# Token gating rewritten with bf16 one-hots and a three-piece split of the gate weights

A Trainium2 kernel in raw Bass, reviewed for correctness before it was run.

## The reference

~~~python
import math
import jax, jax.numpy as jnp
from jax import lax
import numpy as np
D_MODEL = 1024
BATCH = 1
SEQ = 512
DEPTH = 1
DEC_BATCH = 8
DEC_SEQ = 1
PAST_LEN = 4096
PAGE_SIZE = 128
D_MIX = D_MODEL
C_CONV = D_MIX // 2
C_SSM = D_MIX - C_CONV
CONV_WIDTH = 31
SSM_GROUP = 16
SSM_GROUPS = C_SSM // SSM_GROUP
SSM_STATE = 64
PEER_HEADS = 8
N_KEYS = 128
N_EXPERTS = N_KEYS * N_KEYS
PEER_TOPK = 16
D_KEY = 128
PEER_BLOCK = 128
EPS = 1e-6
DT_MIN = 1e-3
DT_MAX = 1e-1
kernel_name = "hybrid_conv_s5_peer_adaln_step"
def rms_norm(x, g):
    x32 = x.astype(jnp.float32)
    y = x32 * lax.rsqrt(jnp.mean(x32 * x32, axis=-1, keepdims=True) + EPS)
    return (y * g.astype(jnp.float32)).astype(x.dtype)
def layer_norm(x, g, b):
    x32 = x.astype(jnp.float32)
    xc = x32 - jnp.mean(x32, axis=-1, keepdims=True)
    y = xc * lax.rsqrt(jnp.mean(xc * xc, axis=-1, keepdims=True) + EPS)
    return (y * g.astype(jnp.float32) + b.astype(jnp.float32)).astype(x.dtype)
def ada_mod(c, w, b):
    return jax.nn.silu(c) @ w + b
def modulate(h, shift, scale):
    return h * (1.0 + scale[:, None, :]) + shift[:, None, :]
def causal_depthwise_conv(h, buf, w, b):
    full = jnp.concatenate([buf.astype(h.dtype), h], axis=1)
    out = lax.conv_general_dilated(
        full, w[:, None, :].astype(h.dtype), window_strides=(1,), padding='VALID',
        dimension_numbers=('NWC', 'WIO', 'NWC'), feature_group_count=h.shape[-1])
    return out + b.astype(h.dtype), full[:, -(CONV_WIDTH - 1):]
def ssm_discretize(lam_re, lam_im, log_dt, b_re, b_im):
    lr = lam_re.astype(jnp.float32)
    li = lam_im.astype(jnp.float32)
    dt = jnp.exp(log_dt.astype(jnp.float32))[:, None]
    mag = jnp.exp(lr * dt)
    ang = li * dt
    ar = mag * jnp.cos(ang)
    ai = mag * jnp.sin(ang)
    den = lr * lr + li * li
    cr = ((ar - 1.0) * lr + ai * li) / den
    ci = (ai * lr - (ar - 1.0) * li) / den
    br = b_re.astype(jnp.float32)
    bi = b_im.astype(jnp.float32)
    bbar_re = cr[..., None] * br - ci[..., None] * bi
    bbar_im = cr[..., None] * bi + ci[..., None] * br
    return ar, ai, bbar_re, bbar_im
def _ssm_combine(e1, e2):
    a1r, a1i, b1r, b1i = e1
    a2r, a2i, b2r, b2i = e2
    return (a1r * a2r - a1i * a2i,
            a1r * a2i + a1i * a2r,
            a2r * b1r - a2i * b1i + b2r,
            a2r * b1i + a2i * b1r + b2i)
def s5_mixer(u, h0_re, h0_im, lam_re, lam_im, log_dt, b_re, b_im, c_re, c_im, d_skip, w_glu):
    bsz, seqlen, _ = u.shape
    u32 = u.astype(jnp.float32)
    ug = u32.reshape(bsz, seqlen, SSM_GROUPS, SSM_GROUP)
    ar, ai, bbr, bbi = ssm_discretize(lam_re, lam_im, log_dt, b_re, b_im)
    xr = jnp.einsum('blgp,gnp->blgn', ug, bbr)
    xi = jnp.einsum('blgp,gnp->blgn', ug, bbi)
    h0r = h0_re.astype(jnp.float32)
    h0i = h0_im.astype(jnp.float32)
    xr = xr.at[:, 0].add(ar * h0r - ai * h0i)
    xi = xi.at[:, 0].add(ar * h0i + ai * h0r)
    arb = jnp.broadcast_to(ar, xr.shape)
    aib = jnp.broadcast_to(ai, xr.shape)
    _, _, hr, hi = lax.associative_scan(_ssm_combine, (arb, aib, xr, xi), axis=1)
    y = (jnp.einsum('blgn,gpn->blgp', hr, c_re.astype(jnp.float32))
         - jnp.einsum('blgn,gpn->blgp', hi, c_im.astype(jnp.float32)))
    y = y.reshape(bsz, seqlen, C_SSM) + d_skip.astype(jnp.float32) * u32
    z = jax.nn.gelu(y)
    out = z * jax.nn.sigmoid(z @ w_glu.astype(jnp.float32))
    return out.astype(u.dtype), hr[:, -1], hi[:, -1]
def peer_ffn(h, w_q, keys, u_tab, v_tab):
    bsz, seqlen, dm = h.shape
    t = bsz * seqlen
    x = h.reshape(t, dm)
    q = (x @ w_q).astype(jnp.float32).reshape(t, PEER_HEADS, 2, D_KEY // 2)
    s = jnp.einsum('thsk,hsnk->thsn', q, keys.astype(jnp.float32))
    s1, i1 = lax.top_k(s[:, :, 0], PEER_TOPK)
    s2, i2 = lax.top_k(s[:, :, 1], PEER_TOPK)
    cand_s = (s1[..., :, None] + s2[..., None, :]).reshape(t, PEER_HEADS, PEER_TOPK * PEER_TOPK)
    cand_i = (i1[..., :, None] * N_KEYS + i2[..., None, :]).reshape(t, PEER_HEADS, PEER_TOPK * PEER_TOPK)
    top_s, pos = lax.top_k(cand_s, PEER_TOPK)
    idx = jnp.take_along_axis(cand_i, pos, axis=-1)
    g = jax.nn.softmax(top_s, axis=-1)
    nsel = PEER_HEADS * PEER_TOPK
    idx = idx.reshape(t, nsel)
    g = g.reshape(t, nsel).astype(h.dtype)
    pad = (-t) % PEER_BLOCK
    nb = (t + pad) // PEER_BLOCK
    xp = jnp.pad(x, ((0, pad), (0, 0))).reshape(nb, PEER_BLOCK, dm)
    ip = jnp.pad(idx, ((0, pad), (0, 0))).reshape(nb, PEER_BLOCK, nsel)
    gp = jnp.pad(g, ((0, pad), (0, 0))).reshape(nb, PEER_BLOCK, nsel)
    def block(args):
        xb, ib, gb = args
        ub = jnp.take(u_tab, ib, axis=0)
        vb = jnp.take(v_tab, ib, axis=0)
        act = jax.nn.gelu(jnp.einsum('tkd,td->tk', ub, xb))
        return jnp.einsum('tk,tkd->td', gb * act, vb)
    out = lax.map(block, (xp, ip, gp))
    return out.reshape(nb * PEER_BLOCK, dm)[:t].reshape(bsz, seqlen, dm)
def trunk_layer(x, c, conv_buf, h0_re, h0_im, lp):
    (norm1_g, norm2_g, w_ada, b_ada, w_in, conv_w, conv_b, conv_ln_g, conv_ln_b,
     lam_re, lam_im, log_dt, b_re, b_im, c_re, c_im, d_skip, w_glu, w_out,
     peer_w_q, peer_keys, peer_u, peer_v) = lp
    sh1, sc1, g1, sh2, sc2, g2 = jnp.split(ada_mod(c, w_ada, b_ada), 6, axis=-1)
    h = modulate(rms_norm(x, norm1_g), sh1, sc1)
    z = h @ w_in
    a = z[..., :C_CONV]
    gate = z[..., C_CONV:2 * C_CONV]
    u = z[..., 2 * C_CONV:]
    hc = a * jax.nn.sigmoid(gate)
    hc, new_buf = causal_depthwise_conv(hc, conv_buf, conv_w, conv_b)
    hc = jax.nn.silu(layer_norm(hc, conv_ln_g, conv_ln_b))
    hs, hT_re, hT_im = s5_mixer(u, h0_re, h0_im, lam_re, lam_im, log_dt, b_re, b_im,
                                c_re, c_im, d_skip, w_glu)
    mix = jnp.concatenate([hc, hs.astype(hc.dtype)], axis=-1) @ w_out
    x = x + g1[:, None, :] * mix
    h2 = modulate(rms_norm(x, norm2_g), sh2, sc2)
    x = x + g2[:, None, :] * peer_ffn(h2, peer_w_q, peer_keys, peer_u, peer_v)
    return x, new_buf, hT_re, hT_im
def setup_inputs(seed: int = 0) -> dict:
    key = jax.random.key(seed)
    ks = list(jax.random.split(key, 40))
    f32 = jnp.float32
    def nrm(k, shape, scale):
        return jax.random.normal(k, shape, f32) * scale
    n_idx = jnp.arange(SSM_STATE, dtype=f32)
    lam_re = -0.5 + nrm(ks[0], (DEPTH, SSM_GROUPS, SSM_STATE), 0.01)
    lam_im = math.pi * n_idx[None, None, :] + nrm(ks[1], (DEPTH, SSM_GROUPS, SSM_STATE), 0.01)
    log_dt = jax.random.uniform(ks[2], (DEPTH, SSM_GROUPS), f32, math.log(DT_MIN), math.log(DT_MAX))
    return {
        "x_prompt": nrm(ks[3], (BATCH, SEQ, D_MODEL), 1.0),
        "x_sample": nrm(ks[4], (DEC_BATCH, DEC_SEQ, D_MODEL), 1.0),
        "state_conv": nrm(ks[5], (DEPTH, DEC_BATCH, CONV_WIDTH - 1, C_CONV), 0.5),
        "state_ssm_re": nrm(ks[6], (DEPTH, DEC_BATCH, SSM_GROUPS, SSM_STATE), 0.1),
        "state_ssm_im": nrm(ks[7], (DEPTH, DEC_BATCH, SSM_GROUPS, SSM_STATE), 0.1),
        "c_prompt": nrm(ks[8], (BATCH, D_MODEL), 1.0),
        "c_sample": nrm(ks[9], (DEC_BATCH, D_MODEL), 1.0),
        "norm1_g": 1.0 + nrm(ks[10], (DEPTH, D_MODEL), 0.02),
        "norm2_g": 1.0 + nrm(ks[11], (DEPTH, D_MODEL), 0.02),
        "w_ada": nrm(ks[12], (DEPTH, D_MODEL, 6 * D_MODEL), 0.5 * D_MODEL ** -0.5),
        "b_ada": nrm(ks[13], (DEPTH, 6 * D_MODEL), 0.01),
        "w_in": nrm(ks[14], (DEPTH, D_MODEL, 2 * C_CONV + C_SSM), D_MODEL ** -0.5),
        "conv_w": nrm(ks[15], (DEPTH, CONV_WIDTH, C_CONV), CONV_WIDTH ** -0.5),
        "conv_b": nrm(ks[16], (DEPTH, C_CONV), 0.01),
        "conv_ln_g": 1.0 + nrm(ks[17], (DEPTH, C_CONV), 0.02),
        "conv_ln_b": nrm(ks[18], (DEPTH, C_CONV), 0.01),
        "ssm_lambda_re": lam_re,
        "ssm_lambda_im": lam_im,
        "ssm_log_dt": log_dt,
        "ssm_b_re": nrm(ks[19], (DEPTH, SSM_GROUPS, SSM_STATE, SSM_GROUP), (2 * SSM_GROUP) ** -0.5),
        "ssm_b_im": nrm(ks[20], (DEPTH, SSM_GROUPS, SSM_STATE, SSM_GROUP), (2 * SSM_GROUP) ** -0.5),
        "ssm_c_re": nrm(ks[21], (DEPTH, SSM_GROUPS, SSM_GROUP, SSM_STATE), SSM_STATE ** -0.5),
        "ssm_c_im": nrm(ks[22], (DEPTH, SSM_GROUPS, SSM_GROUP, SSM_STATE), SSM_STATE ** -0.5),
        "ssm_d": nrm(ks[23], (DEPTH, C_SSM), 1.0),
        "ssm_w_glu": nrm(ks[24], (DEPTH, C_SSM, C_SSM), C_SSM ** -0.5),
        "w_out": nrm(ks[25], (DEPTH, D_MIX, D_MODEL), D_MIX ** -0.5),
        "peer_w_q": nrm(ks[26], (DEPTH, D_MODEL, PEER_HEADS * D_KEY), D_MODEL ** -0.5),
        "peer_keys": nrm(ks[27], (DEPTH, PEER_HEADS, 2, N_KEYS, D_KEY // 2), (D_KEY // 2) ** -0.5),
        "peer_u": nrm(ks[28], (DEPTH, N_EXPERTS, D_MODEL), D_MODEL ** -0.5),
        "peer_v": nrm(ks[29], (DEPTH, N_EXPERTS, D_MODEL), PEER_HEADS ** -0.5),
        "final_norm_g": 1.0 + nrm(ks[30], (D_MODEL,), 0.02),
        "w_ada_final": nrm(ks[31], (D_MODEL, 2 * D_MODEL), 0.5 * D_MODEL ** -0.5),
        "b_ada_final": nrm(ks[32], (2 * D_MODEL,), 0.01),
    }
def reference(x_prompt, x_sample, state_conv, state_ssm_re, state_ssm_im, c_prompt, c_sample,
              norm1_g, norm2_g, w_ada, b_ada, w_in, conv_w, conv_b, conv_ln_g, conv_ln_b,
              ssm_lambda_re, ssm_lambda_im, ssm_log_dt, ssm_b_re, ssm_b_im, ssm_c_re, ssm_c_im,
              ssm_d, ssm_w_glu, w_out, peer_w_q, peer_keys, peer_u, peer_v,
              final_norm_g, w_ada_final, b_ada_final):
    def run(x, c, conv_bufs, h_re, h_im):
        new_conv, new_re, new_im = [], [], []
        for l in range(DEPTH):
            lp = (norm1_g[l], norm2_g[l], w_ada[l], b_ada[l], w_in[l], conv_w[l], conv_b[l],
                  conv_ln_g[l], conv_ln_b[l], ssm_lambda_re[l], ssm_lambda_im[l], ssm_log_dt[l],
                  ssm_b_re[l], ssm_b_im[l], ssm_c_re[l], ssm_c_im[l], ssm_d[l], ssm_w_glu[l],
                  w_out[l], peer_w_q[l], peer_keys[l], peer_u[l], peer_v[l])
            x, nb, nr, ni = trunk_layer(x, c, conv_bufs[l], h_re[l], h_im[l], lp)
            new_conv.append(nb)
            new_re.append(nr)
            new_im.append(ni)
        shift, scale = jnp.split(ada_mod(c, w_ada_final, b_ada_final), 2, axis=-1)
        y = modulate(rms_norm(x, final_norm_g), shift, scale)
        return y, jnp.stack(new_conv), jnp.stack(new_re), jnp.stack(new_im)
    bp = x_prompt.shape[0]
    zero_conv = jnp.zeros((DEPTH, bp, CONV_WIDTH - 1, C_CONV), x_prompt.dtype)
    zero_h = jnp.zeros((DEPTH, bp, SSM_GROUPS, SSM_STATE), jnp.float32)
    y_prompt, conv_p, re_p, im_p = run(x_prompt, c_prompt, zero_conv, zero_h, zero_h)
    y_sample, conv_s, re_s, im_s = run(x_sample, c_sample, state_conv, state_ssm_re, state_ssm_im)
    return (y_prompt, y_sample, conv_p, conv_s, re_p, im_p, re_s, im_s)
_drawn_inputs = setup_inputs
def setup_inputs(seed=0):
    import zlib
    import numpy as np
    out = dict(_drawn_inputs(seed))
    spreads = {}
    factors = {'norm1_g': 2.803,
     'norm2_g': 7.044,
     'conv_b': 8.0,
     'conv_ln_g': 8.0,
     'conv_ln_b': 26.388,
     'ssm_lambda_re': 13.249,
     'ssm_c_re': 7.624,
     'ssm_c_im': 7.022,
     'final_norm_g': 7.666,
     'b_ada_final': 4.18}
    for name, (base, spread) in spreads.items():
        noise = np.random.default_rng([zlib.crc32(name.encode()), seed]).standard_normal(out[name].shape)
        drawn = base * np.exp(spread * noise) if base else spread * noise
        out[name] = __import__('jax').numpy.asarray(drawn.astype(out[name].dtype))
    for name, factor in factors.items():
        out[name] = (out[name] * factor).astype(out[name].dtype)
    return out
~~~

## The kernel before

This version passed the check below.

Parts that the change does not touch are left out, as marked.

~~~python
from contextlib import ExitStack
import concourse.bass as bass
from concourse import mybir
F32 = mybir.dt.float32
F32R = mybir.dt.float32r
U32 = mybir.dt.uint32
I32 = mybir.dt.int32
ALU = mybir.AluOpType
ACT = mybir.ActivationFunctionType
AX = mybir.AxisListType
P = 128
D = 1024
KD = D // P
TP, TS = 512, 8
T = TP + TS
L = 8
NC = TP // L
HALVES = ((0, TP // 2), (TP // 2, T))
CC = 512
CT = CC // P
CW = 31
SG, SQ, SN = 32, 16, 64
ST = SG * SN // P
HEADS, NK, TOPK, DK = 8, 128, 16, 64
NSEL = HEADS * TOPK
RC = 4
NCAND = RC * TOPK + (TOPK - RC) * RC
TILES = ((0, 128), (128, 256), (256, 336), (336, 428), (428, 520))
NTT = len(TILES)
EPS = 1e-6
NRAW = 4
RAW = 1024
JB = 8
NB = NK // JB
GBLK = 16
TPD = 3
ND = TILES[TPD][0]
GT = 92
NG = T - ND
NGT = 4
NGG = NG // NGT
NGA = GT // NGT
NGS = ND // GBLK
GPB = GBLK // 4
OHR = 8
GATE0 = 38
GATE1 = GATE0 + 74
GCH = 119
PRE = 120
AFTER_SCAN = 37
CP = CT - 1
CH = 2
PT = 16
CQ = 32
VR0 = 4
VG = 2
GA = 4
HR = 2
NSMALL = 4
NLATE = 7
NMOD = 64
SH1, SC1, G1, SH2, SC2, G2, SHF, SCF = (8 * i for i in range(8))
INV2PI = 0.15915494309189535
TWO_PI_HI = 6.28125
TWO_PI_LO = 2 * 3.141592653589793 - 6.28125
MAGIC = 12582912.0
LOG2E = 1.4426950408889634
LN2_HI = 0.693359375
LN2_LO = -2.12194440e-4
PI_IN = 3.1415925
NEG = -3.0e38
PAIR = 16
def ada(pair, first, last):
    return [("ada", PAIR * pair + KD * c + q) for q in range(first, last) for c in range(2)]
def tiles_of(kind, *indices):
    return [(kind, f) for f in indices]
STREAM = (ada(0, 0, KD) + tiles_of("in", 8, 9, 10, 11, 0, 4, 1, 5, 2, 6, 3, 7)
          + ada(1, 0, KD) + ada(2, 0, KD) + tiles_of("out", 0, 1, 2, 3, 4, 5, 6, 7)
          + tiles_of("q", 0, 1) + ada(3, 0, 2)
          + [tile for f in range(2, KD) for tile in tiles_of("q", f) + ada(3, f, f + 1)])
NPRE = len(STREAM)
SPLIT = [_n for _n, (_kind, _) in enumerate(STREAM) if _kind in ("in", "out", "q")]
NSP = len(SPLIT)
FSP = {_kind: [STREAM[_n][0] for _n in SPLIT].index(_kind) for _kind in ("in", "out", "q")}
assert NSP % 2 == 0
assert NPRE % NRAW == 0
FIRST = {}
# ... lines 88 to 93 left out
def build(nc, dr, out):
    with ExitStack() as base:
        def sb(stack, name, shape, dt=F32):
            return stack.enter_context(nc.sbuf_tensor(name, shape, dt))
        def sem(name):
            return base.enter_context(nc.semaphore(name))
        hd = nc.dram_tensor("act_spill", [NK, P, T], F32, kind="Internal").ap()
        gpd = nc.dram_tensor("gate_spill", [NB, P, NGS, JB * GBLK], F32, kind="Internal").ap()
        vrd = nc.dram_tensor("v_rows", [P * NK, D], F32, kind="Internal").ap()
        ud = nc.dram_tensor("u_shuffle", [SG, SQ, L, NC], F32, kind="Internal").ap()
        usd = nc.dram_tensor("u_sample_shuffle", [SG, SQ, TS], F32, kind="Internal").ap()
# ... lines 105 to 110 left out
        ident = sb(base, "ident", [P, P])
        iota = sb(base, "iota", [P, P])
        rstd = sb(base, "rstd", [P, T])
        sq = sb(base, "sq", [P, 2, T])
# ... lines 115 to 118 left out
        ps = base.enter_context(nc.psum_tensor("ps", [P, 8, 512], F32))
        with ExitStack() as s5:
# ... lines 121 to 126 left out
            FO = sb(s5, "FO", [P, 2, ST, L, SQ])
# ... lines 128 to 130 left out
            ET = sb(s5, "ET", [P, 2, ST, P])
# ... lines 132 to 134 left out
            U = sb(s5, "U", [P, SG, NC + 2 * TS])
            S = sb(s5, "S", [P, 2, ST, NC + TS])
# ... lines 137 to 148 left out
            PW = sb(s5, "PW", [P, 2, ST, L + 1])
            PR = sb(s5, "PR", [P, 2, ST, L + 1])
            K = sb(s5, "K", [P, 40, ST])
            ki = sb(s5, "ki", [P, ST], I32)
            ssn = sb(s5, "ssn", [P, 2, ST, TS])
            with ExitStack() as xs:
                XI = sb(xs, "XI", [P, ST, 2 * L - 1, SQ])
            with ExitStack() as vs:
                V = sb(vs, "V", [P, 2, ST, NC + 2 * TS])
                wt = sb(vs, "wt", [P, ST, NC])
        flat = mixin[:, :, :].rearrange("p k t -> p (k t)")
        XR = flat[:, 0:ST * (2 * L - 1) * SQ].rearrange("p (t m q) -> p t m q", t=ST, q=SQ)
        R = flat[:, 0:2 * ST * NC].rearrange("p (a t c) -> p a t c", a=2, t=ST)
        W2 = flat[:, 2 * ST * NC:4 * ST * NC].rearrange("p (a t c) -> p a t c", a=2, t=ST)
        W2f = flat[:, 2 * ST * NC:4 * ST * NC].rearrange("p (a n) -> p a n", a=2)
        xt = hc[:, :, :].rearrange("p a n -> p (a n)")[:, 0:ST * L * SQ].rearrange(
            "p (t m q) -> p t m q", t=ST, q=SQ)
        Ysb = ET[0:NC + TS, :, :, :].rearrange("p a t n -> p (a t n)").rearrange(
            "p (t i m) -> p t i m", t=CT, i=L)
        yT = h1[:, 0:CT, :]
        uflat = uT[:, :, :].rearrange("p t n -> p (t n)")
        tapd = uflat[:, 0:CW * CQ].rearrange("p (w j) -> p w j", j=CQ)
        idq = uflat[:, CW * CQ:(CW + 1) * CQ]
        csum = h1[:, CT:KD, 0:TP]
        tapd2 = wt[:, :, :].rearrange("p t c -> p (t c)")[:, 0:PT * CQ].rearrange("p (w j) -> p w j", j=CQ)
        csum2 = mixin[:, 0:4, 0:TP]
        MQ = (2 * L - 1) * SQ
        Kt = h1[:, 0:2, :].rearrange("p k t -> p (k t)")[:, 0:ST // 4 * MQ].rearrange("p (n m) -> p n m", m=MQ)
        with ExitStack() as tk:
            hl = sb(tk, "hl", [P, 2, 2, RAW], F32R)
            actr = sb(tk, "actr", [P, HR, T])
            selT = sb(tk, "selT", [P, 3, T])
            idv = sb(tk, "v_row_index", [P, NG], U32)
            ida = sb(tk, "act_index", [P, NG], U32)
            idf = sb(tk, "act_index_part", [P, NG])
            ga = sb(tk, "gathered_act", [P, NG])
            Wd = sb(tk, "Wd", [P, 2, NGT, 32])
            with ExitStack() as tp:
                h2 = sb(tp, "h2", [P, 2, KD, T], F32R)
                with ExitStack() as ts_:
                    v16 = sb(ts_, "v16", [P, HEADS, 2, TOPK])
                    i16 = sb(ts_, "i16", [P, HEADS, 2, TOPK], U32)
                    i16f = sb(ts_, "i16f", [P, HEADS, 2, TOPK])
                    pos = sb(ts_, "pos", [P, NSEL], U32)
                    rf = sb(ts_, "rf", [P, 4, NSEL])
                    late = sb(ts_, "late", [P, NSEL])
                    rs = sb(ts_, "rs", [P, 2, NTT * HEADS])
                    expo = sb(ts_, "expo", [P, NTT, NSEL])
                    selv = sb(ts_, "selv", [P, NTT, 3, NSEL])
                    ohA = sb(ts_, "ohA", [P, OHR, P])
                    ohB = sb(ts_, "ohB", [P, OHR, P])
                    with ExitStack() as e1:
                        cand = sb(e1, "cand", [P, HEADS, NCAND])
                        wk = sb(e1, "wk", [P, 2 * NK])
                        rr = sb(e1, "rr", [P, 4, NSEL], U32)
                    eq = sb(ts_, "eq", [P, NSEL, TOPK])
                with ExitStack() as qs:
                    h2f = sb(qs, "h2f", [P, KD, T])
                    qT = sb(qs, "qT", [P, HEADS, T])
                    keys = sb(qs, "keys_sb", [P, HEADS, NK])
                sb(tp, "queries_place", [P, 2 * KD * T + HEADS * NK])
                with ExitStack() as ss:
                    stage = sb(ss, "stage", [P, 2, NK, GBLK])
                sc = sb(tp, "sc", [P, NTT, 2 * HEADS, NK])
            with ExitStack() as cs:
                WH1 = sb(cs, "WH1", [P, 2, JB, ND], F32R)
                gout = sb(cs, "gathered_rows", [P, D])
                gsq = sb(cs, "gathered_squares", [P, KD, NG])
                sb(cs, "h2_tail", [P, 2 * KD * (T - ND) - D - KD * NG])
                vring = sb(cs, "v_rows_ring", [P, VG, NGT, D])
                hring = sb(cs, "hring", [P, 4, ND])
                wf = sb(cs, "wf", [P, 2, ND])
                gbp0 = sb(cs, "gbp0", [P, NGS, JB, GBLK])
                WH0 = sb(cs, "WH0", [P, 2, JB, ND], F32R)
                gbp1 = sb(cs, "gbp1", [P, NGS, JB, GBLK])
        WHL = (WH0, WH1)
        GBP = (gbp0, gbp1)
        yo = vring[:, :, :, :].rearrange("p a c d -> p (a c d)")[:, 0:KD * T].rearrange("p (k t) -> p k t", k=KD)
        s_small = sem("small_inputs_loaded")
        s_par = sem("state_parameters_loaded")
        s_late = sem("conv_and_state_inputs_loaded")
        s_c = sem("c_loaded")
        s_gw = sem("glu_weights_loaded")
        s_xl = sem("x_loaded")
        s_raw = [sem(f"weight_tile_loaded_{i}") for i in range(NRAW)]
        s_const = sem("constants_written")
        s_silz = sem("silu_c_columns_zeroed")
        s_sil = sem("silu_c_ready")
        s_sq = sem("square_ready")
        s_squ = sem("square_used")
        s_stat = sem("column_sums_ready")
        s_rec = sem("reciprocal_ready")
        s_rstd = sem("rstd_ready")
        s_hs = sem("normed_scaled")
        s_h = sem("normed_shifted")
        s_mod = sem("modulation_tile_summed")
        s_ade = sem("modulation_rows_copied")
        s_adt = sem("modulations_transposed")
        s_mods = sem("modulations_ready")
        s_win = sem("input_projection_ready")
        s_uev = sem("u_copied")
        s_sig = sem("gate_sigmoid_ready")
        s_hc = sem("glu_rows_ready")
        s_ush = sem("u_stored")
        s_ul = sem("u_chunks_loaded")
        s_v = sem("vector_chain")
        s_p = sem("pool_chain")
        s_a = sem("scalar_chain")
        s_trig_in = sem("angles_ready")
        s_trig = sem("sin_cos_ready")
        s_Xr = sem("chunk_input_factors_ready")
# ... lines 260 to 307 left out
        s_hst = [sem(f"activation_stored_{i}") for i in range(HR)]
        s_oh = sem("one_hots_ready")
        s_tok = sem("token_gated")
        s_gev = sem("gates_copied")
        s_gst = [sem(f"gates_stored_{i}") for i in range(2)]
# ... lines 313 to 323 left out
        s_vd = sem("v_rows_summed")
        s_io = sem("iota_in_psum")
        s_go = sem("gathered_rows_copied")
        s_got = sem("gathered_rows_transposed")
# ... lines 328 to 346 left out
        H_AT = {3: (4, 5), 4: (6, 7), 5: (8, 9), 6: (10, 11)}
        W_AT = {3: (0, 1), 4: (2, 3), 5: (4, 5), 6: (6, 7)}
        tiles_tapped = [0] * CT
        CHUNK_BANKS = ((0, 3), (1, 4), (2, 5), (0, 3))
        GLU_BANKS = ((1, 2), (0, 3))
        HALF_BANKS = (3, 4, 5, 7)
        SELC = 3
# ... lines 354 to 371 left out
        SET_END = {mm + 1: group_of(mm) // NGA for mm in range(NK)
# ... lines 373 to 380 left out
        SQ_BEFORE = {"rms1": 0, "conv": KD, "rms2": KD + CT, "final": 2 * KD + CT}
        SQU_BEFORE = {"rms1": 0, "conv": KD - 1, "rms2": KD + CT - 2, "final": 2 * KD + CT - 3}
        STAT = {"rms1": 1, "mean": 2, "conv": 3, "rms2": 4, "final": 5}
        RSTD = {"rms1": 1, "conv": 2, "rms2": 3, "final": 4}
        APPLY = {"rms1": 0, "rms2": 1, "final": 2}
# ... lines 386 to 477 left out
        def _(pool):
# ... lines 479 to 490 left out
            pool.memset(S[:, :, :, 0:1], 0.0)
            link(pool.iota(iota[:], pattern=[[1, P]], base=0, channel_multiplier=0,
                           allow_small_or_imprecise_dtypes=True))
            pool.affine_select(out=ident[:], in_=ident[:], compare_op=ALU.not_equal, fill=1.0,
                               base=0, pattern=[[-1, P]], channel_multiplier=1).then_inc(s_const, 1)
            def split_lo(k, ring):
                pool.wait_ge(s_hi, k + 1)
                pool.tensor_tensor(ring[:, k % 2, 1, :], raw[:, SPLIT[k] % NRAW, :], ring[:, k % 2, 0, :].bitcast(F32),
                                   ALU.subtract).then_inc(s_lo, 1)
            def load_chunk_rows(i):
                if i < L:
# ... lines 502 to 530 left out
            def low_half(n, half):
                c = slice(512 * half, 512 * half + 512)
                pool.wait_ge(s_whi, 2 * n + half + 1)
                pool.tensor_tensor(hl[:, n % 2, 1, c], raw[:, n % NRAW, c], hl[:, n % 2, 0, c].bitcast(F32),
                                   ALU.subtract).then_inc(s_wlo, 1)
            def gather_acts(g):
                after(pool, s_wd, g - GA + 1)
                for c in range(NGT):
                    tok = g * NGT + c
                    pool.indirect_dma_start(ga[:, tok:tok + 1], None, hd.rearrange("n p (t o) -> (n p t) o", o=1),
                                            bass.IndirectOffsetOnAxis(ap=ida[:, tok:tok + 1], axis=0))\
                        .then_inc(s_ga[g % GA], 16)
            def gather_v(g, c):
                tok = g * NGT + c
                if c == 0:
                    after(pool, s_vd, g - VG + 1)
                pool.indirect_dma_start(vring[:, g % VG, c, :], None, vrd,
                                        bass.IndirectOffsetOnAxis(ap=idv[:, tok:tok + 1], axis=0))\
                    .then_inc(s_gv[g % VG], 16)
            for k in range(FSP["q"], NSP):
# ... lines 551 to 576 left out
        def _(act):
# ... lines 578 to 769 left out
            def gate_copy(g):
                step, i = divmod(g, GPB)
                if i == 0 and step >= 2:
                    act.wait_ge(s_gst[step % 2], 16 * (step // 2))
                act.wait_ge(s_tok, 4 * (g + 1))
                act.activation(stage[:, step % 2, :, 4 * i:4 * i + 4].rearrange("p j t -> p t j"),
                               ps[:, 4 + g % 2, :].rearrange("p (t j) -> p t j", t=4), ACT.Copy).then_inc(s_gev, 1)
# ... lines 777 to 782 left out
            for m in range(NK):
# ... lines 784 to 794 left out
                if m == GATE0 - 1:
                    act.wait_ge(s_selp, 1)
                    for kind in range(3):
                        act.activation(selT[:, kind, 0:ND], ps[:, 4 + kind, 0:ND], ACT.Copy).then_inc(s_gev, 1)
                if m == GCH - 3:
                    exponents(TPD, NTT, 2)
                if m == GCH - 1:
                    act.wait_ge(s_selp, 2)
                    act.activation(selT[:, :, ND:T], ps[:, 4:7, 0:NG], ACT.Copy).then_inc(s_gev, 1)
                for j in W_AT.get(m - PRE, ()):
                    weighted_hi(j)
# ... lines 806 to 834 left out
        def _(dve):
# ... lines 836 to 842 left out
            def cmul(o, a, b, t):
                dve.tensor_tensor(o[0], a[0], b[0], ALU.mult)
                tt(t, a[1], b[1], ALU.mult)
                tt(o[0], o[0], t, ALU.subtract)
                dve.tensor_tensor(o[1], a[0], b[1], ALU.mult)
                tt(t, a[1], b[0], ALU.mult)
# ... lines 849 to 851 left out
            def exp_exact(dst, src, t, r, p):
                link(dve.tensor_scalar(t, src, LOG2E, MAGIC, ALU.mult, ALU.add))
                link(dve.tensor_scalar(t, t, MAGIC, None, ALU.subtract))
                link(dve.tensor_scalar(t, t, 127.0, -126.0, ALU.min, ALU.max))
                link(dve.scalar_tensor_tensor(r, t, -LN2_HI, src, ALU.mult, ALU.add))
# ... lines 857 to 873 left out
            link(dve.tensor_scalar(k(6), ANG, INV2PI, MAGIC, ALU.mult, ALU.add))
            link(dve.tensor_scalar(k(6), k(6), MAGIC, None, ALU.subtract))
            link(dve.scalar_tensor_tensor(k(7), k(6), -TWO_PI_HI, ANG, ALU.mult, ALU.add))
            link(dve.scalar_tensor_tensor(k(10), k(6), -TWO_PI_LO, k(7), ALU.mult, ALU.add))
# ... lines 878 to 882 left out
            SIN, COS = k(12), k(13)
# ... lines 884 to 896 left out
            AM, DEN, CR, CI = k(14), k(15), k(16), k(17)
# ... lines 898 to 906 left out
            tt(k(18), AM, li, ALU.mult)
            tt(CI, CI, k(18), ALU.subtract)
            tt(CR, CR, DEN, ALU.mult)
            tt(CI, CI, DEN, ALU.mult)
# ... lines 911 to 921 left out
            def split_lo(k, ring=hlm):
                dve.wait_ge(s_hi, k + 1)
                dve.tensor_tensor(ring[:, k % 2, 1, :], raw[:, SPLIT[k] % NRAW, :], ring[:, k % 2, 0, :].bitcast(F32),
                                  ALU.subtract).then_inc(s_lo, 1)
            pw, bb = powers(PR, 1), over(Bb)
            dve.wait_ge(s_const, 1)
            dve.tensor_tensor(XR[:, :, 0:L, :], pw[0], bb[0], ALU.mult)
            tt(xt, pw[1], bb[1], ALU.mult)
            tt(XR[:, :, 0:L, :], XR[:, :, 0:L, :], xt, ALU.subtract)
            def modulations(pair):
                dve.wait_ge(s_adt, pair + 1)
# ... lines 933 to 974 left out
            def h1_low(q):
                dve.wait_ge(s_h, q + 1)
                dve.scalar_tensor_tensor(h1lo[:, q, 0:TP], h1[:, q, 0:TP], mods[:, SH1 + q, 0:1],
                                         rhi[:, q, 0:TP].bitcast(F32), ALU.add, ALU.subtract).then_inc(s_h1l, 1)
            def first_splits(q):
                if q == 0:
# ... lines 981 to 984 left out
            dve.wait_ge(s_h1s, 1)
            dve.tensor_tensor(h1lo[:, :, TP:T], h1[:, :, TP:T], rhi[:, :, TP:T].bitcast(F32), ALU.subtract)\
                .then_inc(s_h1l, 1)
            for q in range(KD):
# ... lines 989 to 1013 left out
            OWN_TAPS = [0 if u == CP else CW - PT if u == CH else CW for u in range(CT)]
            latest = [CP]
            def conv_taps(count, tiles):
                for _ in range(count):
                    left = sorted((u for u in tiles if taps[u] < OWN_TAPS[u]), key=lambda u: taps[u] - OWN_TAPS[u])
                    if not left:
                        return
                    t = left[0] if left[0] != latest[0] or len(left) == 1 else left[1]
                    latest[0] = t
                    w = taps[t]
# ... lines 1024 to 1084 left out
            tt(wt[:], vr, R[:, 1], ALU.mult)
            tt(W2[:, 1], W2[:, 1], wt[:], ALU.subtract)
            link(dve.tensor_copy(wt[:], per_state(MAG8, NC)))
            link(dve.memset(wt[:, :, 0:1], 0.0))
# ... lines 1089 to 1092 left out
            tt(wt[:], W2[:, 1], R[:, 1], ALU.mult)
            dve.tensor_tensor(S[:, 0, :, 1:NC], V[:, 0, :, 0:NC - 1], wt[:, :, 0:NC - 1], ALU.subtract)
            tt(ssp[:, 0, :], V[:, 0, :, NC - 1], wt[:, :, NC - 1], ALU.subtract)
            dve.tensor_tensor(V[:, 1, :, 0:NC], W2[:, 0], R[:, 1], ALU.mult)
            tt(wt[:], W2[:, 1], R[:, 0], ALU.mult)
# ... lines 1098 to 1100 left out
            def rows_lo(c, done):
                dve.wait_ge(s_rh, done)
                dve.tensor_tensor(mixlo[:, c, :], mixin[:, c, :], rhi[:, c, :].bitcast(F32),
                                  ALU.subtract).then_inc(s_rl, 1)
            modulations(1)
            dve.tensor_tensor(tapd2, cw[:, CH, CW - PT:CW].rearrange("p (w o) -> p w o", o=1).broadcast_to([P, PT, CQ]),
# ... lines 1107 to 1156 left out
                    a1 = [PW[:, a, :, 1:2].broadcast_to([P, ST, TS]) for a in (0, 1)]
                    cmul([ssn[:, 0], ssn[:, 1]], a1, [h0[:, 0], h0[:, 1]], wt[:, :, 0:TS])
                    dve.tensor_tensor(ssn[:], ssn[:], V[:, :, :, NC + TS:NC + 2 * TS], ALU.add).then_inc(s_S, 1)
            modulations(2)
            gain(1, SC2)
            variance("rms2", D)
            dve.wait_ge(s_os, 16 * (CT + 3))
            def h2_low(q):
                dve.wait_ge(s_h, KD + q + 1)
                dve.scalar_tensor_tensor(h2[:, 1, q, 0:TP], h2f[:, q, 0:TP], mods[:, SH2 + q, 0:1],
                                         h2[:, 0, q, 0:TP].bitcast(F32), ALU.add, ALU.subtract).then_inc(s_h2l, 1)
            apply_norm("rms2", h2f, SH2)
            dve.wait_ge(s_h2s, 1)
            dve.tensor_tensor(h2[:, 1, :, TP:T], h2f[:, :, TP:T], h2[:, 0, :, TP:T].bitcast(F32), ALU.subtract)\
                .then_inc(s_h2l, 1)
            for q in range(KD):
                h2_low(q)
            dve.wait_ge(s_lo, FSP["q"] + 2)
            split_lo(FSP["q"] + 2, hl)
            modulations(3)
            gain(2, SCF)
            dve.wait_ge(s_h2l, KD + 1)
            def scores_half(t):
                dve.wait_ge(s_sc, t + 1)
                for q in range(2, 4):
                    part, h4 = divmod(q, 2)
                    last = dve.tensor_copy(sc[0:size(t), t, 8 * h4 + part:8 * h4 + 8:2, :],
                                           ps[0:size(t), 4 * (1 - t % 2) + q, :].rearrange("p (a n) -> p a n", n=NK))
                last.then_inc(s_scd, 1)
            for t in range(NTT):
                scores_half(t)
            dve.wait_ge(s_act, NTT)
            dve.wait_ge(s_scd, NTT)
            dve.memset(Wd[:], 0.0)
            dve.tensor_copy(ps[:, 7, 0:P], iota[:]).then_inc(s_io, 1)
            def row_weights(g):
                dve.wait_ge(s_ga[g % GA], 16 * NGT * (g // GA + 1))
                if g >= 2:
                    dve.wait_ge(s_vd, g - 1)
                    dve.memset(Wd[:, g % 2, :, (g - 2) % NGA], 0.0)
                c = slice(NGT * g, NGT * (g + 1))
                dve.tensor_tensor(Wd[:, g % 2, :, g % NGA], ga[:, c], selT[:, 2, ND + NGT * g:ND + NGT * (g + 1)],
                                  ALU.mult).then_inc(s_wd, 1)
            def select(t, passed):
                nt = size(t)
                A = slice(0, nt)
                def top16(vals, idx_, src, width):
                    link(dve.max(vals[:, 0:8], src))
                    dve.max_index(idx_[:, 0:8], vals[:, 0:8], src)
                    link(dve.match_replace(wk[A, 0:width], vals[:, 0:8], src, NEG))
                    link(dve.max(vals[:, 8:16], wk[A, 0:width]))
                    link(dve.max_index(idx_[:, 8:16], vals[:, 8:16], wk[A, 0:width]))
                for h in range(HEADS):
                    for s in range(2):
                        top16(v16[A, h, s, :], i16[A, h, s, :], sc[A, t, 2 * h + s, :], NK)
                        passed(0.026 * (2 * h + s + 1))
                dve.tensor_copy(i16f[A], i16[A])
                for c0, a0, na, nb in ((0, 0, RC, TOPK), (RC * TOPK, RC, TOPK - RC, RC)):
                    last = dve.tensor_tensor(
                        cand[A, :, c0:c0 + na * nb].rearrange("p h (a b) -> p h a b", b=nb),
                        v16[A, :, 0, a0:a0 + na].rearrange("p h (a o) -> p h a o", o=1).broadcast_to([nt, HEADS, na, nb]),
                        v16[A, :, 1, 0:nb].rearrange("p h (o b) -> p h o b", o=1).broadcast_to([nt, HEADS, na, nb]), ALU.add)
                link(last)
                passed(0.45)
                for h in range(HEADS):
                    top16(selv[A, t, 2, h * TOPK:(h + 1) * TOPK], pos[A, h * TOPK:(h + 1) * TOPK],
                          cand[A, h], NCAND)
                    passed(0.45 + 0.026 * (h + 1))
                dve.tensor_scalar(rr[A, 0, :], pos[A, :], 4, None, ALU.logical_shift_right)
# ... lines 1226 to 1229 left out
                dve.tensor_scalar(late[A, :], rf[A, 2, :], float(RC * TOPK // 4), None, ALU.is_ge)
                link(dve.tensor_scalar(rf[A, 2, :], rf[A, 2, :], float(RC * TOPK // 4 - RC), None, ALU.subtract))
                tt(rf[A, 2:4, :], rf[A, 2:4, :], rf[A, 0:2, :], ALU.subtract)
                tt(rf[A, 2:4, :], rf[A, 2:4, :], late[A, :].rearrange("p (o n) -> p o n", o=1).broadcast_to(
                    [nt, 2, NSEL]), ALU.mult)
                tt(rf[A, 0:2, :], rf[A, 0:2, :], rf[A, 2:4, :], ALU.add)
                passed(0.72)
                for s in range(2):
                    tt(eq[A], rf[A, s, :].rearrange("p (n o) -> p n o", o=1).broadcast_to([nt, NSEL, TOPK]),
                       iota[A, 0:TOPK].rearrange("p (o r) -> p o r", o=1).broadcast_to([nt, NSEL, TOPK]), ALU.is_equal)
                    passed(0.77 + 0.14 * s)
                    eq4 = eq[A].rearrange("p (h n) r -> p h n r", h=HEADS)
                    tt(eq4, eq4, i16f[A, :, s, :].rearrange("p h (o r) -> p h o r", o=1).broadcast_to(
                        [nt, HEADS, TOPK, TOPK]), ALU.mult)
                    passed(0.82 + 0.14 * s)
                    link(dve.tensor_reduce(selv[A, t, s, :], eq[A], AX.X, ALU.add))
                    passed(0.86 + 0.14 * s)
            def exponents_in(t0, t1):
                nt = size(t0)
                A = slice(0, nt)
                top = selv[A, t0:t1, 2, :].rearrange("p t (h n) -> p t h n", h=HEADS)
                dve.tensor_tensor(expo[A, t0:t1, :].rearrange("p t (h n) -> p t h n", h=HEADS), top,
                                  top[:, :, :, 0:1].broadcast_to([nt, t1 - t0, HEADS, TOPK]), ALU.subtract).then_inc(s_exi, 1)
            def softmax(t0, t1, done):
                nt = size(t0)
                A = slice(0, nt)
                dve.wait_ge(s_exo, done)
                e = selv[A, t0:t1, 2, :].rearrange("p t (h n) -> p t h n", h=HEADS)
                r = slice(t0 * HEADS, t1 * HEADS)
                link(dve.tensor_reduce(rs[A, 0, r].rearrange("p (t h) -> p t h", h=HEADS), e, AX.X, ALU.add))
                link(dve.reciprocal(rs[A, 1, r], rs[A, 0, r]))
                dve.tensor_tensor(e, e, rs[A, 1, r].rearrange("p (t h o) -> p t h o", h=HEADS, o=1).broadcast_to(
                    [nt, t1 - t0, HEADS, TOPK]), ALU.mult).then_inc(s_top, 1)
            link(dve.memset(selv[64:P, TPD - 1, 2, :], 0.0))
            for t in range(TPD):
                select(t, lambda share: None)
            exponents_in(0, TPD)
            softmax(0, TPD, 1)
            dve.wait_ge(s_gev, SELC)
            dve.wait_ge(s_io, 1)
            made = [0]
            def one_hots_until(count):
                while made[0] < min(count, ND):
                    tok = made[0]
                    after(dve, s_tok, tok - OHR + 1)
                    s = tok % OHR
                    dve.tensor_scalar(ohA[:, s, :], ps[:, 7, 0:P], selT[:, 0, tok:tok + 1], None, ALU.is_equal)
                    dve.tensor_scalar(ohB[:, s, :], ps[:, 7, 0:P], selT[:, 1, tok:tok + 1], selT[:, 2, tok:tok + 1],
                                      ALU.is_equal, ALU.mult).then_inc(s_oh, 1)
                    made[0] += 1
            one_hots_until(OHR)
            for t in range(TPD, NTT):
                select(t, lambda share: one_hots_until(OHR + int((t - TPD + share) / (NTT - TPD) * (ND - OHR))))
            one_hots_until(ND)
            exponents_in(TPD, NTT)
            softmax(TPD, NTT, 2)
            def row_indices():
                dve.wait_ge(s_gev, SELC + NGS * GPB + 1)
                for t in range(TPD, NTT):
                    a, b = TILES[t]
                    last = dve.tensor_scalar(idf[:, a - ND:b - ND], iota[:, 0:b - a], float(a), None, ALU.add)
                link(last)
                tt_ = selT[:, :, ND:T]
                link(dve.scalar_tensor_tensor(idf[:], tt_[:, 0], float(T), idf[:], ALU.mult, ALU.add))
                dve.scalar_tensor_tensor(idv[:], tt_[:, 0], float(NK), tt_[:, 1], ALU.mult, ALU.add)
                dve.scalar_tensor_tensor(ida[:], tt_[:, 1], float(P * T), idf[:], ALU.mult, ALU.add).then_inc(s_idx, 1)
            row_indices()
            def weigh(j):
                b, jj = divmod(j, JB)
                if jj == 0:
                    dve.wait_ge(s_gl[b % 2], 16 * (b // 2 + 1))
                dve.wait_ge(s_hl[j % 4], 16 * (j // 4 + 1))
                after(dve, s_wl, j - 1)
                dve.tensor_tensor(wf[:, j % 2, :].rearrange("p (k t) -> p k t", t=GBLK),
                                  hring[:, j % 4, :].rearrange("p (k t) -> p k t", t=GBLK),
                                  GBP[b % 2][:, :, jj, :], ALU.mult).then_inc(s_w, 1)
            def low(j):
                dve.wait_ge(s_wh, j + 1)
                w = WHL[j // JB % 2]
                dve.tensor_tensor(w[:, 1, j % JB, :], wf[:, j % 2, :], w[:, 0, j % JB, :].bitcast(F32),
                                  ALU.subtract).then_inc(s_wl, 1)
            for j in range(JB):
                weigh(j)
# ... lines 1313 to 1332 left out
            def low_half(n, half):
                c = slice(512 * half, 512 * half + 512)
                dve.wait_ge(s_whi, 2 * n + half + 1)
                dve.tensor_tensor(hl[:, n % 2, 1, c], raw[:, n % NRAW, c], hl[:, n % 2, 0, c].bitcast(F32),
                                  ALU.subtract).then_inc(s_vlo, 1)
            def add_out(mm):
                q = mm % KD
# ... lines 1340 to 1383 left out
        def _(pe):
# ... lines 1385 to 1404 left out
            PASSES = ((0, 0), (0, 1), (1, 0))
# ... lines 1406 to 1454 left out
            HIGH, LOW = ((0, 0), (1, 0)), ((0, 1),)
            ORDER = HIGH + LOW
            K_ORDER = {"out": (4, 5, 6, 7, 0, 1, 2, 3), "q": range(KD), "in": range(KD)}
# ... lines 1458 to 1484 left out
            X = (XR, XI)
            PAIR_AT = {4: 2, 8: 3, 14: 6, 17: 7}
            def chunk_inputs():
# ... lines 1488 to 1490 left out
                for t in range(ST):
                    for g in range(2):
                        for a in range(2):
                            c = (t % 6) * (NC + 2 * TS)
                            last = pe.matmul(ps[64 * g:64 * g + 64, 3 * a + t // 6, c:c + NC + 2 * TS],
                                             ET[:, a, t, 64 * g:64 * g + 64], U[:, 2 * t + g, :], start=True, stop=True)
                last.then_inc(s_V, 1)
            def conv_partial_sums():
# ... lines 1499 to 1623 left out
            modulation_rows(2, 7, KD)
            column_sums(sq_rows, CT, lambda q: (s_sq, SQ_BEFORE["conv"] + q + 1), True)
            pe.wait_ge(s_gsig, CT)
            def third_modulations(t):
# ... lines 1628 to 1639 left out
            for t in range(NTT):
# ... lines 1641 to 1644 left out
                for h in range(HEADS):
                    for part in range(2):
                        rows = slice(DK * part, DK * part + DK)
                        last = pe.matmul(ps[0:b - a, 4 * (1 - t % 2) + 2 * part + h // 4, (h % 4) * NK:(h % 4 + 1) * NK],
                                         qT[rows, h, a:b], keys[rows, h, :], start=True, stop=True)
                last.then_inc(s_sc, 1)
            def chosen_d():
                pe.wait_ge(s_top, 1)
                pe.wait_ge(s_act, NTT)
                pe.wait_ge(s_scd, NTT)
                for kind in range(3):
                    for t in range(TPD):
                        a, b = TILES[t]
                        last = pe.transpose(ps[:, 4 + kind, a:b], selv[0:b - a, t, kind, :], ident[0:b - a, 0:b - a])
                last.then_inc(s_selp, 1)
            def chosen_g():
                pe.wait_ge(s_top, 2)
                pe.wait_ge(s_gev, SELC + GPB * NGS)
                for kind in range(3):
                    for t in range(TPD, NTT):
                        a, b = TILES[t]
                        last = pe.transpose(ps[:, 4 + kind, a - ND:b - ND], selv[0:b - a, t, kind, :],
                                            ident[0:b - a, 0:b - a])
                last.then_inc(s_selp, 1)
            def row_sums(g):
                pe.wait_ge(s_wd, g + 1)
                s, j = divmod(g, NGA)
                pe.wait_ge(s_gv[g % VG], 16 * NGT * (g // VG + 1))
                for half in range(2):
                    for c in range(NGT):
                        last = pe.matmul(ps[32 * c:32 * c + 32, acc_bank(s) + half, :], Wd[:, g % 2, c, :],
                                         vring[:, g % VG, c, 512 * half:512 * half + 512], start=j == 0, stop=j == NGA - 1)
                last.then_inc(s_vd, 1)
            def token(tok):
                g, i = divmod(tok, 4)
                if i == 0:
                    pe.wait_ge(s_gev, SELC + max(g - 1, 0))
                pe.wait_ge(s_oh, tok + 1)
                pe.matmul(ps[:, 4 + g % 2, i * P:(i + 1) * P], ohA[:, tok % OHR, :], ohB[:, tok % OHR, :],
                          start=True, stop=True).then_inc(s_tok, 1)
            def first_product(m):
                pe.wait_ge(s_act, NTT + m - 1)
                for q in range(KD):
                    if q % 4 == 0:
                        pe.wait_ge(s_wlo, 2 * m + q // 4 + 1)
                    for w, r in PASSES:
                        for h, (a, b) in enumerate(HALVES):
                            last = pe.matmul(ps[:, 2 * (m % 2) + h, 0:b - a], hl[:, m % 2, w, q * P:(q + 1) * P],
                                             h2[:, r, q, a:b], start=q == 0 and (w, r) == (0, 0),
                                             stop=q == KD - 1 and (w, r) == (1, 0))
                    if q % 4 == 3:
                        last.then_inc(s_ph, 1)
                    if slot_token(m, q) is not None:
                        token(slot_token(m, q))
            pe.wait_ge(s_scd, NTT - 1)
            for m in range(NK):
                first_product(m)
                if m == GATE0 - 1:
                    chosen_d()
                if m == GCH - 1:
                    chosen_g()
            def final_sums(q):
                pe.wait_ge(s_sq, SQ_BEFORE["final"] + q + 1)
                pe.matmul(ps[:, 4, 0:ND], ones[:], sq[:, q % 2, 0:ND], start=q == 0, stop=q == KD - 1)\
                    .then_inc(s_squ if q < KD - 1 else s_stat, 1)
            pe.wait_ge(s_act, NTT + NK)
            for mm in range(NK):
                b, q = divmod(mm, KD)
                if q == 0:
                    pe.wait_ge(s_wl, JB * (b + 1))
                after(pe, s_x1, KD + mm - 1 if mm >= 2 else 0)
                if mm >= NK - 2:
                    final_sums(2 * (mm - NK + 2))
                    final_sums(2 * (mm - NK + 2) + 1)
# ... lines 1719 to 1740 left out
_OUTS = {"y": (P, KD, T), "conv_p": (P, CT, CW - 1), "conv_s": (P, CT, TS, CW - 1),
# ... lines 1742 to 1780 left out
def kernel(**inputs):
# ... lines 1782 to 1787 left out
    dr = {n: nc.dram_tensor(f"in_{n}", a.shape, F32, kind="ExternalInput").ap() for n, a in arrays.items()}
    out = {n: nc.dram_tensor(f"out_{n}", s, F32, kind="ExternalOutput").ap() for n, s in _OUTS.items()}
# ... lines 1790 to 1800 left out
~~~

## The change

The gate matrix of each dense token is built on TensorE from two one-hot operands. The change makes those operands bf16 and splits every fp32 gate into three bf16 pieces, whose products accumulate in PSUM, so that fp32 accuracy is kept without fp32 matmuls. The iota that the one-hots are compared with is kept in PSUM as packed bf16. Two new buffers, `gp` and `gp16`, hold the pieces, which are computed once before the token loop.

~~~diff
--- before.py
+++ after.py
@@ -2,8 +2,9 @@
 import concourse.bass as bass
 from concourse import mybir
 F32 = mybir.dt.float32
 F32R = mybir.dt.float32r
+BF16 = mybir.dt.bfloat16
 U32 = mybir.dt.uint32
 I32 = mybir.dt.int32
 ALU = mybir.AluOpType
 ACT = mybir.ActivationFunctionType
@@ -42,8 +43,9 @@
 NGA = GT // NGT
 NGS = ND // GBLK
 GPB = GBLK // 4
 OHR = 8
+NP = 3
 GATE0 = 38
 GATE1 = GATE0 + 74
 GCH = 119
 PRE = 120
@@ -194,10 +196,12 @@
                     late = sb(ts_, "late", [P, NSEL])
                     rs = sb(ts_, "rs", [P, 2, NTT * HEADS])
                     expo = sb(ts_, "expo", [P, NTT, NSEL])
                     selv = sb(ts_, "selv", [P, NTT, 3, NSEL])
-                    ohA = sb(ts_, "ohA", [P, OHR, P])
-                    ohB = sb(ts_, "ohB", [P, OHR, P])
+                    ohA = sb(ts_, "ohA", [P, OHR, P], BF16)
+                    ohB = sb(ts_, "ohB", [P, OHR, NP, P], BF16)
+                    gp = sb(ts_, "gate_pieces", [P, NP, ND])
+                    gp16 = sb(ts_, "gate_piece_16", [P, ND], BF16)
                     with ExitStack() as e1:
                         cand = sb(e1, "cand", [P, HEADS, NCAND])
                         wk = sb(e1, "wk", [P, 2 * NK])
                         rr = sb(e1, "rr", [P, 4, NSEL], U32)
@@ -221,8 +225,9 @@
                 gbp0 = sb(cs, "gbp0", [P, NGS, JB, GBLK])
                 WH0 = sb(cs, "WH0", [P, 2, JB, ND], F32R)
                 gbp1 = sb(cs, "gbp1", [P, NGS, JB, GBLK])
         WHL = (WH0, WH1)
+        iota16 = ps[:, 7, 0:P // 2].bitcast(BF16)
         GBP = (gbp0, gbp1)
         yo = vring[:, :, :, :].rearrange("p a c d -> p (a c d)")[:, 0:KD * T].rearrange("p (k t) -> p k t", k=KD)
         s_small = sem("small_inputs_loaded")
         s_par = sem("state_parameters_loaded")
@@ -1187,9 +1192,10 @@
                 scores_half(t)
             dve.wait_ge(s_act, NTT)
             dve.wait_ge(s_scd, NTT)
             dve.memset(Wd[:], 0.0)
-            dve.tensor_copy(ps[:, 7, 0:P], iota[:]).then_inc(s_io, 1)
+            link(dve.tensor_copy(ohA[:, 0, :], iota[:]))
+            dve.tensor_copy(ps[:, 7, 0:P // 2], ohA[:, 0, :].bitcast(F32)).then_inc(s_io, 1)
             def row_weights(g):
                 dve.wait_ge(s_ga[g % GA], 16 * NGT * (g // GA + 1))
                 if g >= 2:
                     dve.wait_ge(s_vd, g - 1)
@@ -1266,17 +1272,27 @@
             exponents_in(0, TPD)
             softmax(0, TPD, 1)
             dve.wait_ge(s_gev, SELC)
             dve.wait_ge(s_io, 1)
+            def gate_pieces():
+                left = selT[:, 2, 0:ND]
+                for k_ in range(NP - 1):
+                    link(dve.tensor_copy(gp16[:], left))
+                    link(dve.tensor_copy(gp[:, k_, :], gp16[:]))
+                    tt(gp[:, NP - 1, :], left, gp[:, k_, :], ALU.subtract)
+                    left = gp[:, NP - 1, :]
+            gate_pieces()
             made = [0]
             def one_hots_until(count):
                 while made[0] < min(count, ND):
                     tok = made[0]
                     after(dve, s_tok, tok - OHR + 1)
                     s = tok % OHR
-                    dve.tensor_scalar(ohA[:, s, :], ps[:, 7, 0:P], selT[:, 0, tok:tok + 1], None, ALU.is_equal)
-                    dve.tensor_scalar(ohB[:, s, :], ps[:, 7, 0:P], selT[:, 1, tok:tok + 1], selT[:, 2, tok:tok + 1],
-                                      ALU.is_equal, ALU.mult).then_inc(s_oh, 1)
+                    dve.tensor_scalar(ohA[:, s, :], iota16, selT[:, 0, tok:tok + 1], None, ALU.is_equal)
+                    for k_ in range(NP):
+                        last = dve.tensor_scalar(ohB[:, s, k_, :], iota16, selT[:, 1, tok:tok + 1],
+                                                 gp[:, k_, tok:tok + 1], ALU.is_equal, ALU.mult)
+                    last.then_inc(s_oh, 1)
                     made[0] += 1
             one_hots_until(OHR)
             for t in range(TPD, NTT):
                 select(t, lambda share: one_hots_until(OHR + int((t - TPD + share) / (NTT - TPD) * (ND - OHR))))
@@ -1679,10 +1695,12 @@
                 g, i = divmod(tok, 4)
                 if i == 0:
                     pe.wait_ge(s_gev, SELC + max(g - 1, 0))
                 pe.wait_ge(s_oh, tok + 1)
-                pe.matmul(ps[:, 4 + g % 2, i * P:(i + 1) * P], ohA[:, tok % OHR, :], ohB[:, tok % OHR, :],
-                          start=True, stop=True).then_inc(s_tok, 1)
+                for k_ in range(NP):
+                    last = pe.matmul(ps[:, 4 + g % 2, i * P:(i + 1) * P], ohA[:, tok % OHR, :], ohB[:, tok % OHR, k_, :],
+                                     start=k_ == 0, stop=k_ == NP - 1)
+                last.then_inc(s_tok, 1)
             def first_product(m):
                 pe.wait_ge(s_act, NTT + m - 1)
                 for q in range(KD):
                     if q % 4 == 0:
~~~

## The check

The check is the build for the chip, then a run in the instruction-level simulator with its race detector on. The run must end, and the outputs must be finite and agree with the reference within bounds. The ways it can end:

A. it passes
B. a data race: two accesses to the same memory (SBUF, PSUM or DRAM) that nothing orders, a PSUM bank conflict among them
C. a semaphore race: a wait that different increments can meet, or an increment or clear that is not ordered with a wait and can change what the wait sees
D. deadlock or hang: instructions wait on each other for ever, whether the build finds the cycle, the simulator stops, or the run times out
E. NaN or inf turns up in an output or on the way
F. wrong values: finite, but they differ from the reference by more than the check allows
G. a read of memory that was never written or still holds another tile's data, or an access out of bounds
H. the build refuses the kernel: no space, an operand or instruction that the hardware rules do not allow, or a check of the builder such as low-precision accumulation
I. the chip stops the program with an error

## The review, before the run

**SBUF layout (least trusted).** Addresses come from nested `ExitStack`s, so the sibling stacks after `h2` share one start. `ts_` overlays `qs`. After both close, `sb(tp, "queries_place", [P, 2 * KD * T + HEADS * NK])` reserves 9344 × 4 = 37376 bytes. `stage` and `sc` both begin after that.

The bytes per partition of `ts_` are:
- `v16`, `i16`, `i16f`: 3072
- `pos` 512, `rf` 2048, `late` 512, `rs` 320
- `expo` 2560, `selv` 7680, which brings the running total to 16704
- `ohA` 2048 and `ohB` 6144, the same 8192 together as before, giving 24896
- `gp` 3·336·4 = 4032 and `gp16` 672, both new, giving 29600
- `eq` 128·16·4 = 8192, giving 37792

Before the change the end was 33088, inside the reserve. Now `eq` passes it by 416 bytes, or 104 floats. Those bytes are also `sc[:, 0, 0, 0:104]` and the start of `stage[:, 0]` (j = 0 to 6). No builder check is visible, because the overlay is deliberate and total space still fits.

**Overlap with `sc`.** This is harmless. Tile 0's scores are read by `top16` before `select(0)` writes `eq`, on the same engine with links between, and later tiles read other parts of `sc`.

**Overlap with `stage`.** `select(3)` and `select(4)` write and read `eq` on rows 0 to 91, interleaved with `one_hots_until`. During that time ACT's `gate_copy` writes `stage[:, step % 2, ...]` and DMAs store it to `gpd`.

At `passed(0.72)` of tile 3, `made` is 8 + int(0.36·328) = 126. The last token's wait guarantees `s_tok` ≥ 118. Through `pe.wait_ge(s_gev, SELC + max(g - 1, 0))`, that covers gate copies 0 to 27 only.

Step 6 sits in `stage[:, 0]` and has just been copied. Its store is guarded by `s_gst`, which ACT waits on at step 8 and DVE never waits on here. DVE's first `eq` write is therefore unordered with that DMA read.

After `passed(0.77)`, `made` is 134, so tokens 128 to 131 may be finished and ACT may write group 32 into `stage[:, 0]`. The following `eq4` multiply reads and writes the same bytes. The `s_tok` waits only look backwards and do not order this pair. If the timing meets, gates and selected indices are also corrupted.

**PSUM iota.** `ohA[:, 0, :].bitcast(F32)` gives 64 words whose high halves are bf16 odd integers. These are normal fp32 values, so the copy keeps the bits, and 0 to 127 are exact in bf16. The PSUM write is 4-byte. Narrow reads at element alignment are legal by the Trainium skill's PSUM page. Bank 7 is free after the `s_scd` wait.

**`ohA` as scratch.** It overlays `qT`, but every score matmul is finished by the `s_sc` waits in `scores_half`. Slot 0 is rewritten only after `dve.wait_ge(s_io, 1)`.

**Gate pieces.** `selT` is ready at `s_gev` ≥ `SELC`. Each step is linked, and the in-place subtraction is elementwise. Three 8-bit significands cover fp32's 24 bits, so numerics hold.

**Matmul group.** `start` is at `k_ == 0` and `stop` at `k_ == 2`, with no other matmul to that bank between. By the skill's PSUM page, `first_mm` clears bits and not data, so finished neighbour slices in the bank survive.

**Counts.** `s_oh` and `s_tok` still rise once per token, each on the last instruction of its group, so the eight-slot ring is safe and no new wait appears. The linked iota copy adds only a step of the DVE chain.

**Operands.** Both pointer scalars are fp32, both matmul operands are bf16 and the output is fp32. Shapes are `[P, 128]` throughout.

**Later overlays.** `vring` and `hring` also cover the grown area. Gathers follow `s_idx`, which comes after `select`. The `hring` load waits are not shown, but that phase is later.

A 0.07, B 0.80, C 0.01, D 0.01, E 0.01, F 0.05, G 0.02, H 0.03, I 0.00.

Forecast: B.

## The result

The version failed with a data race.

~~~text
RaceCondition: Single-core race (core 0)
READ(stage) without proper synchronization with prior op WRITE(eq) which is DVE instruction #1564, but this READ is only synchronized with DVE instructions through #1527. The current op is SDMA packets on HWDGE queue of SP (qSPDynamicHW) engines 0,1,2,3,4,5,6,7,8,9,10,11,12,13,14,15 (#324 on engine 0).
Prior Instruction I-8481 : DVE TensorTensor out=[dt.float32@eq_set:[[2048, 92], [1, 2048]]] in=[dt.float32@rf_set:[[512, 92], [1, 128], [0, 16]], dt.float32@iota_set:[[128, 92], [0, 128], [1, 16]]] op=AluOpType.is_equal  update:S[vector_chain]++1
Current Instruction I-604 :  SP DMACopy wait:S[gates_copied]>=31 out=[dt.float32@gate_spill_set+768:[[2688, 128], [344064, 16], [1, 128]]] in=[dt.float32@stage_set:[[4096, 128], [128, 16], [1, 128]]] queue=qSPDynamicHW mode=Copy oob_is_err=True cce_op=AluOpType.bypass single_packet=False ant_dge_precooked=True  update:S[gates_stored_0]+=16
~~~

## The repair

A later version passed the same check. Against the failing version:

~~~diff
--- before.py
+++ after.py
@@ -179,34 +179,34 @@
         with ExitStack() as tk:
             hl = sb(tk, "hl", [P, 2, 2, RAW], F32R)
             actr = sb(tk, "actr", [P, HR, T])
             selT = sb(tk, "selT", [P, 3, T])
             idv = sb(tk, "v_row_index", [P, NG], U32)
             ida = sb(tk, "act_index", [P, NG], U32)
             idf = sb(tk, "act_index_part", [P, NG])
             ga = sb(tk, "gathered_act", [P, NG])
             Wd = sb(tk, "Wd", [P, 2, NGT, 32])
+            gp = sb(tk, "gate_pieces", [P, NP, ND])
+            gp16 = sb(tk, "gate_piece_16", [P, ND], BF16)
             with ExitStack() as tp:
                 h2 = sb(tp, "h2", [P, 2, KD, T], F32R)
                 with ExitStack() as ts_:
                     v16 = sb(ts_, "v16", [P, HEADS, 2, TOPK])
                     i16 = sb(ts_, "i16", [P, HEADS, 2, TOPK], U32)
                     i16f = sb(ts_, "i16f", [P, HEADS, 2, TOPK])
                     pos = sb(ts_, "pos", [P, NSEL], U32)
                     rf = sb(ts_, "rf", [P, 4, NSEL])
                     late = sb(ts_, "late", [P, NSEL])
                     rs = sb(ts_, "rs", [P, 2, NTT * HEADS])
                     expo = sb(ts_, "expo", [P, NTT, NSEL])
                     selv = sb(ts_, "selv", [P, NTT, 3, NSEL])
                     ohA = sb(ts_, "ohA", [P, OHR, P], BF16)
                     ohB = sb(ts_, "ohB", [P, OHR, NP, P], BF16)
-                    gp = sb(ts_, "gate_pieces", [P, NP, ND])
-                    gp16 = sb(ts_, "gate_piece_16", [P, ND], BF16)
                     with ExitStack() as e1:
                         cand = sb(e1, "cand", [P, HEADS, NCAND])
                         wk = sb(e1, "wk", [P, 2 * NK])
                         rr = sb(e1, "rr", [P, 4, NSEL], U32)
                     eq = sb(ts_, "eq", [P, NSEL, TOPK])
                 with ExitStack() as qs:
                     h2f = sb(qs, "h2f", [P, KD, T])
                     qT = sb(qs, "qT", [P, HEADS, T])
                     keys = sb(qs, "keys_sb", [P, HEADS, NK])
~~~

## Which parts matter

Each of these was run through the same check:

- only the part of the repair at lines 188 to 188 (from `with ExitStack() as tp:`) of the failing version: was refused by the build ("ValueError: Tensor name 'gate_pieces' already used (TensorDebugInfo(tensor_name='gate_pieces', format='NHC', shape=VecI64([128, 3, 336]))) /   line 1810, in kernel: build(nc, dr, out) /   line 204, in build: gp = sb(ts_, "gate_pieces", [P, NP, ND])")

## Why

**The fault.** The two new tiles `gp = sb(ts_, "gate_pieces", [P, NP, ND])` and `gp16 = sb(ts_, "gate_piece_16", [P, ND], BF16)` were placed in `ts_`. Addresses come from nested stacks. After `ts_` and `qs` close, only `sb(tp, "queries_place", [P, 2 * KD * T + HEADS * NK])` keeps their area clear of what follows. It reserves 9344 × 4 = 37376 bytes per partition, and `stage` and `sc` both start right behind it.

Everything in `ts_` up to and including `ohB` takes 24896 bytes, as it did before the change. `gp` adds 4032 and `gp16` adds 672, so `eq` begins at 29600. `eq` is 8192 bytes long and ends at 37792, which is 416 bytes past the reserve. Its last 104 floats are the first 104 floats of `stage[:, 0]`. Before the change `eq` ended at 33088. The build accepted the new layout.

**How the message arises.**
- The SP copy waits for `S[gates_copied]>=31`. `SELC` is 3, so 28 gate groups (0 to 27) are copied, and that completes step 6 at four groups a step. The target offset 768 = 6 × 128 and the semaphore `gates_stored_0` agree. The copy reads `stage[:, 0]`.
- The DVE write is the `is_equal` into `eq` on 92 rows. Its `rf` operand shows no offset, so this is `s` = 0.
- It belongs to tile 3. By then `passed(0.72)` has brought `made` to 8 + 118 = 126, and the last token made, 125, waits for `s_tok` ≥ 118. Through `pe.wait_ge(s_gev, SELC + max(g - 1, 0))` at token 116, that proves `s_gev` ≥ 31.
- That is the very value that releases the SP copy, so from there on the copy and DVE's `eq` write can run side by side. The copy's completion counts on `s_gst`, which ACT next waits on for this half at step 8. No DVE wait implies it yet. Tile 4's write of this kind comes after `s_tok` ≥ 282, which already implies that this store has finished.

The simulator had the `eq` write first, and then a read of shared bytes ordered only with DVE instructions through #1527.

**The repair.** It moves both tiles to `tk`, after `Wd`. `ts_` then ends at 33088 again, 4288 bytes inside the reserve, and everything in `tp` and `cs` moves up by 4704 bytes, the size of the two tiles. `eq` and `stage` no longer share a byte, so this is a cure and not a silencing. No wait, count or instruction changed.

The added lines alone were refused because the name `gate_pieces` was already in use. That shows the two halves are one move and says nothing about the race.

By the arithmetic, less would end this overlap. Moving `gp16` alone leaves the end at 37120, inside the reserve by 256 bytes (not run). Widening `queries_place` by 104 floats would also clear it (not run).

**Not settled.** If waits are not numbered, counting back from #1564 over the four DVE writes of each of tokens 115 to 125 makes #1527 the last `ohB` write of token 116. Which wait gives the copy that order cannot be told, because the lines that order SP's queue are left out. The review's second pair, ACT's group-32 `gate_copy` into `stage[:, 0]` against the `eq4` multiply, was not reported. The run stopped at the first race.

The bf16 gating itself stands: the later version passed with it unchanged.

## On a chip

Yes, it can do harm on a chip: the store can carry 0/1 comparison values to `gate_spill` in place of gates, for rows 0 to 91, the first six `j` and half of the seventh of that step. This rests on the code's byte overlap and on the Trainium skill's overview page ("Trainium Architecture — The Big Picture"), which says engines run independently unless a semaphore orders them. Whether the timing would meet on a chip was not run.

## The review in hindsight

The review was right in letter and cause. The deciding step was adding up `ts_` byte by byte and holding the sum against the reserve: "Now `eq` passes it by 416 bytes, or 104 floats." It then asked of each thing behind the reserve whether it is live while `eq` is written. It cleared `sc` and kept `stage`.

The token count at `passed(0.72)` led to "Step 6 sits in `stage[:, 0]` and has just been copied" and to "DVE's first `eq` write is therefore unordered with that DMA read". The tool named this same pair: the step at offset 768, the wait for 31, and the `is_equal` on 92 rows.

Its further claim about group 32 and the `eq4` multiply follows from the same overlap, but no run shows it. The parts it called safe (packed iota, gate pieces, matmul group, counts) are borne out by the passing version, which keeps them as they were.

## What to carry to other kernels

When a tile is added to a hand-overlaid stack, add up the bytes of that stack again and compare the end with the placeholder that guards what follows. The build here accepted an overrun of 416 bytes. For every neighbour that the overrun reaches, ask who reads or writes it while the grown stack is live, and include DMA stores whose completion only another engine waits for. A buffer that does not fit under the placeholder can go to an outer stack, or the placeholder can grow. Either moves the tiles behind it, and an outer stack may itself share bytes with earlier stacks, so add up and compare again.
